# A change to a kernel

A Trainium2 kernel in raw Bass. Each change is traced through the code before it is run; then its result is given, and at the end why.

## The inputs

From the reference program:

~~~python
D_MODEL = 1024
BATCH = 1
SEQ = 256
DEPTH = 2
POOL_WINDOWS = (2, 4, 8, 16)
POOL_GROUP = 128
POOL_WIDTH = POOL_GROUP * len(POOL_WINDOWS)
ATTN_HEADS = 8
HEAD_DIM = 64
ATTN_WIDTH = ATTN_HEADS * HEAD_DIM
MOBA_BLOCK = 256
MOBA_TOPK = 3
Q_CHUNK = 64
RNN_BLOCKS = 10
RNN_BLOCK = 128
RNN_WIDTH = RNN_BLOCKS * RNN_BLOCK
RNN_CONV = 4
RG_C = 8.0
D_FF = 2816
FFN_CONV = 3
EPS = 1e-6
NEG_INF = -1e30
N_EVEN = (DEPTH + 1) // 2
N_ODD = DEPTH // 2
N_MIXERS = 2
N_SSD_LAYERS = (DEPTH + N_MIXERS - 1) // N_MIXERS
N_MLA_LAYERS = DEPTH // N_MIXERS
N_SUBLAYERS = 3
FFN_RES_WEIGHT = 0.5
NORM_EPS = 1e-6
SSD_EXPAND = 2
D_INNER = SSD_EXPAND * D_MODEL
SSD_HEAD_DIM = 64
SSD_HEADS = D_INNER // SSD_HEAD_DIM
SSD_GROUPS = 8
SSD_HEADS_PER_GROUP = SSD_HEADS // SSD_GROUPS
SSD_STATE = 128
SSD_CONV = 5
SSD_CHUNK = 128
SSD_CONV_CH = D_INNER + 2 * SSD_GROUPS * SSD_STATE
SSD_IN = D_INNER + SSD_CONV_CH + 2 * SSD_HEADS
SSD_NORM_GROUP = D_INNER // SSD_GROUPS
MLA_HEADS = 16
def setup_inputs(seed=0):
    out = dict(first_inputs(seed))
    for name, value in second_inputs(seed + 1).items():
        if name != "x":
            out[name + "_2"] = value
    return out
def setup_inputs(seed=0):
    import zlib
    import numpy as np
    out = dict(_drawn_inputs(seed))
    spreads = {}
    factors = {'pa_q_gain': 4.872,
     'pa_k_gain': 5.288,
     'rg_conv_b': 2.82,
     'rg_b_a': 8.0,
     'rg_b_x': 8.0,
     'ffn_conv_b': 4.939,
     'ssd_conv_b_2': 7.462,
     'ssd_d_2': 8.0,
     'ssd_norm_g_2': 3.054,
     'mla_q_norm_g_2': 8.0,
     'mla_kv_norm_g_2': 7.453,
     'mla_q_head_g_2': 8.0,
     'mla_k_head_g_2': 8.0}
    for name, (base, spread) in spreads.items():
        noise = np.random.default_rng([zlib.crc32(name.encode()), seed]).standard_normal(out[name].shape)
        drawn = base * np.exp(spread * noise) if base else spread * noise
        out[name] = jnp.asarray(drawn.astype(out[name].dtype))
    for name, factor in factors.items():
        out[name] = (out[name] * factor).astype(out[name].dtype)
    return out
~~~

## The kernel

This version passes the check below. Parts that the changes do not touch are left out, as marked.

~~~python
from contextlib import ExitStack
import numpy as np
import concourse.bass as bass
from concourse import mybir
F32 = mybir.dt.float32
F32R = mybir.dt.float32r
I32 = mybir.dt.int32
BF16 = mybir.dt.bfloat16
ALU = mybir.AluOpType
ACT = mybir.ActivationFunctionType
AX = mybir.AxisListType
P = 128
T = 256
# ... lines 14 to 21 left out
RNN = 10
HEADS1, HD1 = 8, 64
SSD_H, SSD_G = 32, 8
MLA_H = 16
EPS = 1e-6
DMA_SCRATCH = 8192
MASKED = -(2.0 ** 100)
STAGES = [("pa_in", 8), ("pa_out", 4), ("f0_up", 22), ("f0_down", 11),
# ... lines 30 to 34 left out
N0, _n = {}, 0
for _name, _s in STAGES:
    N0[_name] = _n
    _n += _s
NSLABS = _n
SLABS = dict(STAGES)
# ... lines 41 to 60 left out
for _name, _s in [("nmix0", 8), ("nmix1", 8), ("nffn0", 8), ("nffn1", 8), ("pool_scale", 4),
# ... lines 62 to 66 left out
                  ("snorm", 16), ("mqn", 3), ("mkn", 2), ("mqh", 1), ("mkh", 1), ("inv_freq", 1)]:
# ... lines 68 to 71 left out
for _name, _s in [("ident", 128), ("ones", 128), ("pair64", 128), ("rows96", 128),
# ... lines 73 to 84 left out
class Steps:
# ... lines 86 to 91 left out
    def wait(self, n):
        self.eng.wait_ge(self.sem, n if self.off is None else self.off + n)
    def link(self, ins):
        self.wait(self.put(ins))
# ... lines 96 to 100 left out
def plus(a, i, k):
    return a if i is None else i * k + a
def build(nc, x, slabs, par, con, tab, small, cvec, pos, wmod, out):
    with ExitStack() as ctx:
# ... lines 105 to 120 left out
        A1 = sb("A1", [P, 16, T])
        A2 = sb("A2", [P, 16, T])
        S = sb("S", [P, 4096])
        PAR = sb("PAR", [P, NPAR])
# ... lines 125 to 129 left out
        MOD = sb("MOD", [P, 2 * 72])
# ... lines 131 to 134 left out
        tiny = sb("tiny", [P, 256])
# ... lines 136 to 138 left out
        cols = sb("cols", [P, 4, 64])
# ... lines 140 to 146 left out
        EX = over("EX", [P, 2, 6, P], F32, hh_at + 16 * T * 4)
# ... lines 148 to 150 left out
        SW = A2[:, 0:12, :].rearrange("p a (b c) -> p (a b) c", c=P)
        INV = A2[:, 12:16, :]
        DIST = A1[:, 8:10, :].rearrange("p a t -> p (a t)")
        VT1 = A1[:, 10:14, :].rearrange("p (k a) t -> p k (a t)", k=2)
        VT2 = A2[:, 0:8, :].rearrange("p (k a) t -> p k (a t)", k=2)
        KPS, KR = A2[:, 8, :], A2[:, 9, :]
# ... lines 157 to 160 left out
        bank = [ctx.enter_context(nc.psum_tensor(f"bank{b}", [P, 512], F32)) for b in range(8)]
        names = """par_loaded late_loaded hi_ready lo_ready slab_used even_evacuated odd_evacuated
            x_ready h_ready pair_summed resid_ready squares_ready squares_folded sum_ready norm_ready
            diag_ready spread_ready scaled_ready xh_ready lin_ready gelu_ready first_queries vec_steps act_steps pool_steps
            identr_ready cond_ready cond_loaded mod_summed mod_taken mod_ready zero_ready
            angle_ready table_ready decay_z decay_u decay_l c4_ready
            qk_squares qk_sum qk_var qk_norm v_kept v_turned vt_ready pooled pool_mixed pool_kept
            cat_hi scores_ready shift_ready exp_ready prob_ready turn_ready turned_ready
            head_ready head_kept
# ... lines 170 to 176 stand in the diff
        q = {name: sem(name) for name in names}
        raw_loaded = [sem(f"raw_loaded{k}") for k in range(RAW)]
        mod_loaded = [sem(f"mod_loaded{k}") for k in range(2)]
        evacuated = (q["even_evacuated"], q["odd_evacuated"])
        block = ctx.enter_context(nc.Block())
        def col(name, k=0, i=None, step=0):
            at = COL[name] + k
            return PAR[:, at:at + 1] if i is None else PAR[:, bass.ds(i * step + at, 1)]
# ... lines 185 to 188 left out
        ident, ones = con_mat("ident"), con_mat("ones")
# ... lines 190 to 192 left out
        def _(sp):
# ... lines 194 to 196 left out
            def load(k, n, i=None):
                sp.wait_ge(q["lo_ready"], plus(2 * (n - RAW + 1), i, 2 * RAW))
                src = slabs[n] if i is None else slabs[i * RAW + n]
# ... lines 200 to 213 left out
        def _(pe):
            mm = nc.tensor.matmul
            def three(dst, n, j, xh, xl, start):
                k = n % SPLIT
                wh, wl = hi[:, k, j * P:(j + 1) * P], lo[:, k, j * P:(j + 1) * P]
                mm(dst, wh, xh, start=start, stop=False, skip_group_check=True)
                mm(dst, wh, xl, start=False, stop=False, skip_group_check=True)
                return mm(dst, wl, xh, start=False, stop=False, skip_group_check=True)
            def up_slab(stage, s, i=None):
                n = N0[stage] + s
                if s >= 4 or i is not None:
# ... lines 225 to 232 left out
            def first_up_slab(stage, preps):
                n = N0[stage]
# ... lines 235 to 241 left out
            def up_stage(stage, preps, between=None):
                loops = SLABS[stage] // 4 - 1 if SLABS[stage] >= 16 and between is None else 0
                first_up_slab(stage, preps)
                for s in range(1, 4 if loops else SLABS[stage]):
                    up_slab(stage, s)
                    if between is not None:
                        between(s)
                if loops:
# ... lines 250 to 252 left out
                    for s in range(4 + 4 * loops, SLABS[stage]):
                        up_slab(stage, s)
            def down_slab(stage, s, i=None):
                n = N0[stage] + s
                pe.wait_ge(q["h_ready"], plus(HID[stage] + s + 1, i, 4))
                for kk in range(2):
                    pe.wait_ge(q["lo_ready"], plus(2 * n + kk + 1, i, 8))
                    for m in range(KD):
                        if i is None:
                            xh, xl = HH[:, 2 * s + kk, :], HL[:, 2 * s + kk, :]
                        else:
                            xh = HH[:, bass.ds(i * 8 + 2 * s + kk, 1), :].rearrange("p a t -> p (a t)")
                            xl = HL[:, bass.ds(i * 8 + 2 * s + kk, 1), :].rearrange("p a t -> p (a t)")
# ... lines 266 to 272 stand in the diff
                       skip_group_check=True)
                loops = SLABS[stage] // 4 if SLABS[stage] > 8 else 0
                if loops:
                    with pe.Fori(0, loops) as i:
# ... lines 277 to 282 stand in the diff
                pe.wait_ge(q["h_ready"], HID[stage] + s + 1)
                pe.wait_ge(q["lo_ready"], 2 * n + 2)
                for m in range(KD):
                    for kk in range(2):
                        last = three(bank[4 + m // 2][:, m % 2 * T:(m % 2 + 1) * T], n, kk * KD + m,
                                     HH[:, 2 * s + kk, :], HL[:, 2 * s + kk, :], start=False)
                    if m % 2 and m < KD - 1:
                        last.then_inc(q["pair_summed"], 1)
                last.then_inc(q["slab_used"], 1)
            norms = [0]
            def norm(bank_of_sums=3):
# ... lines 294 to 297 left out
                for m in (0, 1, 6, 7):
                    if m >= 6:
                        pe.wait_ge(q["squares_ready"], 8 * k + m + 1)
                    for j in range(2):
                        last = mm(sums[:, j:j + 1], S[:, m * T + j * P:m * T + (j + 1) * P], ones[:, 0:1],
                                  start=(m == 0 and j == 0), stop=False, skip_group_check=True)
                last.then_inc(q["sum_ready"], 1)
                pe.wait_ge(q["diag_ready"], k + 1)
                mm(bank[4][:, 0:T], ones, R[:, 0:T], start=True, stop=True).then_inc(q["spread_ready"], 1)
            def attention(done, heads, query, key, value, pairs):
                def scores(h):
                    if h >= 2:
                        pe.wait_ge(q["exp_ready"], done + h - 1)
                    for j in range(2):
                        last = mm(bank[h % 2][:, j * T:(j + 1) * T], query(h, j), key(h),
                                  start=(j == 0), stop=(j == 1), skip_group_check=True)
                    last.then_inc(q["scores_ready"], 1)
                def turn(h):
# ... lines 316 to 318 left out
                    for k in range(2):
                        for j in range(2):
                            at = (h % 2) * 512 + j * T + k * P
                            last = nc.tensor.transpose(bank[2 + h % 2][:, k * T + j * P:k * T + (j + 1) * P],
                                                       S[:, at:at + P], ident)
                    last.then_inc(q["turn_ready"], 1)
                def output(h):
                    pe.wait_ge(q["turned_ready"], done + h + 1)
                    pair, row = h // 2, h % 2 * 64
                    if row == 0 and pair >= 2:
                        pe.wait_ge(q["head_kept"], pairs + pair - 1)
                    for k in range(2):
                        at = 1024 + (h % 2) * 512 + k * T
                        last = mm(bank[4 + pair % 2][row:row + 64, 0:T], value(h, k),
                                  S[:, at:at + T], start=(k == 0), stop=(k == 1), skip_group_check=True)
# ... lines 334 to 345 left out
            def qk_sum(s):
                pe.wait_ge(q["qk_squares"], s - 1)
                mm(bank[2 + s][:, :], con_mat("pair64"), S[:, (s - 2) * 512:(s - 1) * 512],
# ... lines 349 to 352 left out
            for j in range(2):
                for v in range(4):
                    last = nc.tensor.transpose(bank[2 + j][:, v * P:(v + 1) * P],
                                               VRAW[:, v, j * P:(j + 1) * P], ident)
            last.then_inc(q["v_turned"], 1)
            pe.wait_ge(q["vt_ready"], 1)
            attention(0, HEADS1,
                      lambda h, j: A1[h % 2 * 64:h % 2 * 64 + 64, h // 2, j * P:(j + 1) * P],
                      lambda h: A1[h % 2 * 64:h % 2 * 64 + 64, 4 + h // 2, :],
# ... lines 362 to 364 left out
            for g in range(4):
                last = mm(bank[6 + g // 2][:, g % 2 * T:(g % 2 + 1) * T], SW[:, g, :],
                          UP[:, 0, g, PAD:PAD + T], start=(g % 2 == 0), stop=(g % 2 == 1),
                          skip_group_check=True)
# ... lines 369 to 372 left out
            down_stage("f0_down")
            norm()
            def gates(s):
# ... lines 376 to 379 left out
                mm(bank[4 + s % 2][:, 0:T], SW[:, 4 + s, :], S[:, at:at + T], start=True, stop=False,
                   skip_group_check=True)
                mm(bank[4 + s % 2][:, T:2 * T], SW[:, 14 + s, :], S[:, at:at + T], start=False,
                   stop=True, skip_group_check=True).then_inc(q["ri_ready"], 1)
            up_stage("rg_in", 4, lambda s: gates(s - 1) if s >= 1 else None)
            gates(RNN - 1)
            down_stage("rg_out")
            norm()
            up_stage("f1_up", 5)
            down_stage("f1_down")
            norm()
            up_stage("g00_up", 6)
            down_stage("g00_down")
            norm()
            def turn_x(r):
                if r >= 4:
                    pe.wait_ge(q["xs_turned"], r - 3)
                for v in range(4):
                    last = nc.tensor.transpose(bank[4 + r % 4][:, v * P:(v + 1) * P],
                                               XS[:, r // 2 * 4 + v, r % 2 * P:(r % 2 + 1) * P], ident)
                last.then_inc(q["xs_turn"], 1)
            def ssd_between(s):
# ... lines 402 to 406 left out
                if s == 22:
                    pe.wait_ge(q["exponents_ready"], 1)
                    pe.wait_ge(q["xs_turned"], 8)
                    for v in range(4):
                        src = S[0:64, 2048 + (v // 2) * T + v % 2 * P:2048 + (v // 2) * T + v % 2 * P + P]
                        last = nc.tensor.transpose(bank[4][:, v * 64:(v + 1) * 64], src,
                                                   CN[0:64, CON["ident"]:CON["ident"] + 64])
                    last.then_inc(q["col_turn"], 1)
            up_stage("ssd_in", 7, ssd_between)
            def expo(h):
                if h >= 2:
                    pe.wait_ge(q["decay_ready"], h - 1)
                b = 2 + 2 * (h % 2)
                for d, (spans, mask) in enumerate([(((0, 0, T), (T, P, P)), 0), (((0, 0, P), (P, 0, T)), 1)]):
                    sel = identr[0:64, 32 * d + h:32 * d + h + 1].to_broadcast([64, P])
                    first = True
                    for at, t0, w in spans:
                        for part in range(2):
                            mm(bank[b + d][:, at:at + w], sel, acr[:, part, t0:t0 + w], start=first,
                               stop=False, skip_group_check=True)
                            first = False
                    for at in (0, T):
                        last = mm(bank[b + d][:, at:at + P], identr[:, :], maskr[:, mask * P:(mask + 1) * P],
                                  start=False, stop=False, skip_group_check=True)
                last.then_inc(q["expo_ready"], 1)
            def cb(g):
                if g >= 2:
                    pe.wait_ge(q["mt_ready"], 4 * (g - 1))
                for j in range(2):
                    last = mm(bank[g % 2][:, j * T:(j + 1) * T], A2[:, g, j * P:(j + 1) * P], A2[:, 8 + g, :],
                              start=(j == 0), stop=(j == 1), skip_group_check=True)
                last.then_inc(q["cb_ready"], 1)
            pe.wait_ge(q["even_evacuated"], EV0["ssd_in"] + 13)
            pe.wait_ge(q["odd_evacuated"], OD0["ssd_in"] + 12)
            pe.wait_ge(q["cols_ready"], 1)
# ... lines 442 to 469 stand in the diff
            norm()
            up_stage("g10_up", 9)
            down_stage("g10_down")
            norm()
            up_stage("mla_in", 10)
            pe.wait_ge(q["lat_kept"], 3)
            for k in range(3):
                mm(bank[4][:, 0:T], ones, S[:, k * T:(k + 1) * T], start=(k == 0), stop=False,
                   skip_group_check=True)
            for k in range(3, 5):
                mm(bank[4][:, T:2 * T], ones, S[:, k * T:(k + 1) * T], start=False, stop=False,
                   skip_group_check=True)
            mm(bank[5][:, 0:T], con_mat("rope_rows"), S[:, 5 * T:6 * T], start=True,
               stop=True).then_inc(q["lat_sum"], 1)
            pe.wait_ge(q["pe_scaled"], 1)
            mm(bank[6][:, 0:T], con_mat("rope_sum"), A1[:, 5, :], start=True,
               stop=True).then_inc(q["rope_summed"], 1)
            pe.wait_ge(q["x_ready"], 88)
            def mq_sum(u):
# ... lines 489 to 491 left out
                mm(bank[4 + u % 2][:, :], con_mat("rows96"), S[:, u % 2 * 512:u % 2 * 512 + 512],
                   start=True, stop=True).then_inc(q["mq_sum"], 1)
            for s in range(4):
                n = N0["mla_uq"] + s
# ... lines 496 to 511 left out
            def mk_sum(u):
# ... lines 513 to 517 left out
                mm(bank[4 + u % 2][:, :], CN[0:64, CON["ones"]:CON["ones"] + P],
                   S[0:64, u % 2 * 512:u % 2 * 512 + 512], start=True, stop=True).then_inc(q["mk_sum"], 1)
            for s in range(2):
                n = N0["mla_ukv"] + s
# ... lines 522 to 535 left out
            for r in range(4):
# ... lines 537 to 540 left out
                for v in range(8):
                    last = nc.tensor.transpose(bank[6 + r % 2][:, v * 64:(v + 1) * 64],
                                               A1[64:P, 8 * half + v, j * P:(j + 1) * P],
                                               CN[64:P, CON["ident"] + 64:CON["ident"] + P])
# ... lines 545 to 554 left out
            down_stage("g11_down")
        @block.scalar
        def _(act):
            f = nc.scalar.activation
            def split_hi(n, i=None):
# ... lines 560 to 564 left out
                for h in range(2):
                    at = slice(h * HALF, (h + 1) * HALF)
                    f(hi[:, n % SPLIT, at], raw[:, n % RAW, at], ACT.Copy).then_inc(q["hi_ready"], 1)
            def down_stage(stage, between={}):
                loops = SLABS[stage] // 4 if SLABS[stage] > 8 and not between else 0
                if loops:
                    with act.Fori(0, loops) as i:
                        for s in range(4):
                            split_hi(N0[stage] + s + 2, i)
                for s in range(4 * loops, SLABS[stage] - 1):
                    split_hi(N0[stage] + s + 2)
                    if s in between:
                        between[s]()
            norms = [0]
            def norm(stage, layer=0, shift=None, bank_of_sums=3, then=None):
                k = norms[0]
                norms[0] += 1
                f(tiny[:, 61:62], tiny[:, 60:61], ACT.Sqrt)
                for m, w in ((0, 2), (2, 2), (4, 2), (6, 1), (7, 1)):
                    if k:
                        act.wait_ge(q["resid_ready"], 8 * (k - 1) + m + w)
                    f(S[:, m * T:(m + w) * T], X[:, m:m + w, :].rearrange("p a t -> p (a t)"),
                      ACT.Square).then_inc(q["squares_ready"], w)
                act.wait_ge(q["sum_ready"], k + 1)
                f(tiny[:, 52:54], bank[bank_of_sums][:, 0:2], ACT.Sqrt, scale=1.0 / D,
                  bias=tiny[:, 59:60]).then_inc(q["norm_ready"], 1)
                split_hi(N0[stage] + 1)
                for kt in range(KD):
                    act.wait_ge(q["scaled_ready"], 8 * k + kt + 1)
                    if shift is None:
                        f(XH[:, kt, :], S[:, kt * T:(kt + 1) * T], ACT.Copy).then_inc(q["xh_ready"], 1)
                    else:
                        f(XH[:, kt, :], S[:, kt * T:(kt + 1) * T], ACT.Identity,
                          bias=MOD[:, 72 * layer + shift + kt:72 * layer + shift + kt + 1]).then_inc(q["xh_ready"], 1)
                if then is not None:
                    f(tiny[:, 61:62], tiny[:, 60:61], then)
            def conv_ffn(stage, layer):
                def pair(p, i=None):
                    b = p % 2
                    for side in range(2):
# ... lines 605 to 609 left out
                        for m in range(2):
                            k = 2 * p + m + 22 * side
                            last = f(S[:, b * 1024 + side * 512 + m * T:b * 1024 + side * 512 + (m + 1) * T],
                                     bank[n % 4][:, m * T:(m + 1) * T], ACT.Identity,
                                     scale=col(f"fconv{layer}", 88 + k, i, 4),
                                     bias=col(f"fconvb{layer}", k, i, 4))
# ... lines 616 to 626 left out
            def gated_ffn(stage):
                def pair(p, i=None):
# ... lines 629 to 643 left out
            def attention(done, heads, scale, scores, cat, pairs):
                def exps(h):
# ... lines 646 to 648 left out
                    for j in range(2):
                        at = h % 2 * 512 + j * T
                        last = f(S[:, at:at + T], scores(h, j), ACT.Exp, scale=scale,
                                 bias=tiny[:, h % 2 * 8 + 2 + j:h % 2 * 8 + 3 + j],
                                 accum_out=tiny[:, h % 2 * 8 + 4 + j:h % 2 * 8 + 5 + j])
                    last.then_inc(q["exp_ready"], 1)
                def keep_pair(p):
                    act.wait_ge(q["head_ready"], done + 2 * p + 2)
                    f(cat(p), bank[4 + p % 2][:, 0:T], ACT.Copy).then_inc(q["head_kept"], 1)
                exps(0)
                for h in range(heads):
# ... lines 660 to 665 left out
                    f(S[:, at:at + 512], bank[2 + h % 2][:, :], ACT.Copy).then_inc(q["turned_ready"], 1)
# ... lines 667 to 681 left out
            for s in range(8):
                split_hi(s + 2)
                act.wait_ge(q["slab_used"], s + 1)
                if s < 2:
                    if s == 0:
                        act.wait_ge(q["pool_steps"], 1)
                    f(UP[:, 0, 2 * s:2 * s + 2, PAD:PAD + T],
                      bank[s % 4][:, :].rearrange("p (a t) -> p a t", a=2), ACT.Copy).then_inc(evacuated[s % 2], 1)
                elif s < 6:
                    f(S[:, (s - 2) * 512:(s - 1) * 512], bank[s % 4][:, :],
                      ACT.Square).then_inc(q["qk_squares"], 1)
                else:
                    f(VRAW[:, 2 * (s - 6):2 * (s - 5), :],
                      bank[s % 4][:, :].rearrange("p (a t) -> p a t", a=2), ACT.Copy).then_inc(evacuated[s % 2], 1)
                if 3 <= s <= 6:
                    at = 2048 + (s - 3) * 512
                    act.wait_ge(q["qk_var"], s - 2)
                    f(S[:, at:at + 512], S[:, at:at + 512], ACT.Sqrt).then_inc(q["qk_norm"], 1)
            act.wait_ge(q["v_turned"], 1)
            for j in range(2):
                last = f(VT1[:, j, :], bank[2 + j][:, :], ACT.Copy)
# ... lines 703 to 707 left out
            for g in range(4):
                last = f(CAT1[:, g, :], bank[6 + g // 2][:, g % 2 * T:(g % 2 + 1) * T], ACT.Copy,
                         scale=col("pool_scale", g))
# ... lines 711 to 714 left out
            for s in range(3):
                split_hi(N0["pa_out"] + s + 2)
            norm("f0_up", bank_of_sums=6, then=ACT.Gelu_apprx_tanh)
            conv_ffn("f0_up", 0)
            def softplus_1():
                f(tiny[:, 20:30], col_span("lam", 10), ACT.Abs).then_inc(q["act_steps"], 1)
                act.wait_ge(q["act_steps"], 2)
                f(tiny[:, 20:30], tiny[:, 20:30], ACT.Exp, scale=-1.0).then_inc(q["decay_z"], 1)
                f(tiny[:, 50:51], col("a_log"), ACT.Exp).then_inc(q["decay_z"], 1)
            def softplus_2():
                act.wait_ge(q["decay_u"], 1)
                f(tiny[:, 40:50], tiny[:, 30:40], ACT.Ln).then_inc(q["decay_l"], 1)
            down_stage("f0_down", {3: softplus_1, 4: softplus_2})
            norm("rg_in", then=ACT.Gelu_apprx_tanh)
            def gate_tanhs(s):
                act.wait_ge(q["ri_ready"], s + 1)
                f(A1[:, s, :], bank[4 + s % 2][:, 0:T], ACT.Tanh, scale=0.5,
                  bias=c4[:, 2 * RNN + s:2 * RNN + s + 1])
                f(S[:, 512 + s % 2 * T:512 + (s % 2 + 1) * T], bank[4 + s % 2][:, T:2 * T], ACT.Tanh,
                  scale=0.5, bias=c4[:, 3 * RNN + s:3 * RNN + s + 1]).then_inc(q["it_ready"], 1)
            act.wait_ge(q["c4_ready"], 1)
            for s in range(RNN):
                n = N0["rg_in"] + s
# ... lines 738 to 742 left out
                f(S[:, s % 2 * T:(s % 2 + 1) * T], bank[n % 4][:, T:2 * T], ACT.Identity,
                  scale=col("rconv", 30 + s), bias=col("rconvb", s)).then_inc(q["lin_ready"], 1)
# ... lines 745 to 748 left out
            for s in range(RNN):
                at = 1024 + s * T
                f(S[:, at:at + T], A1[:, s, :], ACT.Tanh, scale=c4[:, s:s + 1],
                  bias=c4[:, s:s + 1]).then_inc(q["act_steps"], 1)
                act.wait_ge(q["act_steps"], 2 + RNN + s + 1)
                f(A1[:, s, :], A1[:, s, :], ACT.Exp, scale=c4[:, RNN + s:RNN + s + 1],
                  bias=c4[:, RNN + s:RNN + s + 1]).then_inc(q["rg_exp"], 1)
            for s in range(RNN):
                at = 1024 + s * T
                act.wait_ge(q["rg_arg"], s + 1)
                f(S[:, at:at + T], S[:, at:at + T], ACT.Sqrt).then_inc(q["rg_root"], 1)
            down_stage("rg_out")
            norm("f1_up", then=ACT.Gelu_apprx_tanh)
            conv_ffn("f1_up", 1)
            down_stage("f1_down")
# ... lines 764 to 769 left out
            down_stage("g00_down", {4: rope_table})
            norm("ssd_in", 0, 24, then=ACT.Silu)
            def ssd_silu(s):
                e, v = up_count("ssd_in", s)
                act.wait_ge(e, v)
                dst = (A2 if s < 8 else XS)[:, 2 * (s % 8):2 * (s % 8) + 2, :]
                f(dst, S[:, s % 2 * 512:(s % 2 + 1) * 512].rearrange("p (a t) -> p a t", a=2),
                  ACT.Silu).then_inc(q["silu_ready"], 1)
            for s in range(25):
                n = N0["ssd_in"] + s
                split_hi(n + 2)
                act.wait_ge(q["slab_used"], n + 1)
                if s < 16:
                    if s >= 2:
                        act.wait_ge(q["silu_ready"], s - 1)
                    for m in range(2):
                        last = f(S[:, s % 2 * 512 + m * T:s % 2 * 512 + (m + 1) * T],
                                 bank[n % 4][:, m * T:(m + 1) * T], ACT.Identity,
                                 scale=col("sconv", 64 + 2 * s + m), bias=col("sconvb", 2 * s + m))
# ... lines 789 to 791 left out
                elif s == 16:
                    ssd_silu(15)
                    f(S[0:64, 2048:2304], bank[n % 4][0:64, 0:T], ACT.Identity,
                      bias=PAR[0:64, COL["dt_bias"]:COL["dt_bias"] + 1]).then_inc(evacuated[0], 1)
                else:
                    f(A1[:, 2 * (s - 17):2 * (s - 16), :],
                      bank[n % 4][:, :].rearrange("p (a t) -> p a t", a=2), ACT.Silu).then_inc(evacuated[s % 2], 1)
                if s == 17:
                    act.wait_ge(evacuated[0], EV0["ssd_in"] + 9)
                    f(S[0:64, 2304:2560], S[0:64, 2048:2304], ACT.Abs).then_inc(q["act_steps"], 1)
                    act.wait_ge(q["act_steps"], 2 + 2 * RNN + 1)
                    f(S[0:64, 2304:2560], S[0:64, 2304:2560], ACT.Exp, scale=-1.0).then_inc(q["dt_z"], 1)
                if s == 18:
# ... lines 805 to 810 stand in the diff
                    act.wait_ge(q["mt_ready"], h - 1)
                b, E = 2 + 2 * (h % 2), EX[:, h % 2]
                f(E[:, 0:2, :].rearrange("p a t -> p (a t)"), bank[b][:, 0:T], ACT.Exp, bias=cols[:, 2, h:h + 1])
# ... lines 814 to 830 stand in the diff
            down_stage("ssd_out")
            norm("g01_up", 0, 48, then=ACT.Silu)
            gated_ffn("g01_up")
            down_stage("g01_down")
            act.wait_ge(q["mod_ready"], 2)
            norm("g10_up", 1, 0, then=ACT.Silu)
            gated_ffn("g10_up")
            down_stage("g10_down")
            norm("mla_in", 1, 24)
            for s in range(3):
                n = N0["mla_in"] + s
                split_hi(n + 2)
                act.wait_ge(q["slab_used"], n + 1)
                two = bank[n % 4][:, :].rearrange("p (a t) -> p a t", a=2)
                f(A1[:, 2 * s:2 * s + 2, :], two, ACT.Copy).then_inc(evacuated[s % 2], 1)
                f(S[:, 2 * s * T:2 * (s + 1) * T].rearrange("p (a t) -> p a t", a=2), two,
                  ACT.Square).then_inc(q["lat_kept"], 1)
            act.wait_ge(q["lat_var"], 1)
            f(R[:, :], R[:, :], ACT.Sqrt).then_inc(q["lat_root"], 1)
            for k in range(5):
                act.wait_ge(q["lat_scaled"], k + 1)
                f(XH[:, k, :], A1[:, k, :], ACT.Copy).then_inc(q["lat_hi"], 1)
            def mq_root(u):
                act.wait_ge(q["mq_var"], u + 1)
                at = 2048 + u % 2 * 512
                f(S[:, at:at + 512], S[:, at:at + 512], ACT.Sqrt).then_inc(q["mq_root"], 1)
            for u in range(8):
                n = N0["mla_uq"] + u // 2
# ... lines 859 to 867 left out
                f(S[:, u % 2 * 512:u % 2 * 512 + 512], src[:, :], ACT.Square)
                f(S[:, 1024 + u % 2 * 512:1536 + u % 2 * 512], src[:, :], ACT.Copy,
                  scale=col("mqh")).then_inc(q["mq_kept"], 1)
            mq_root(6)
            mq_root(7)
            def mk_root(u):
                act.wait_ge(q["mk_var"], u + 1)
                at = 2048 + u % 2 * 512
                f(S[:, at:at + 512], S[:, at:at + 512], ACT.Sqrt).then_inc(q["mk_root"], 1)
            for u in range(8):
                n = N0["mla_ukv"] + u // 4
# ... lines 879 to 888 left out
                f(S[0:64, u % 2 * 512:u % 2 * 512 + 512], src[0:64, :], ACT.Square)
                f(A1[64:P, 2 * u:2 * u + 2, :], src[64:P, :].rearrange("p (a t) -> p a t", a=2),
                  ACT.Copy).then_inc(q["mk_kept"], 1)
            mk_root(7)
            act.wait_ge(q["mk_ready"], 8)
            attention(HEADS1, MLA_H, 96 ** -0.5,
                      lambda h, j: bank[h % 2][:, j * T:(j + 1) * T],
                      lambda p: A1[:, p, :], HEADS1 // 2)
            act.wait_ge(q["head_kept"], 12)
            cat_hi(A1)
            for s in range(3):
                split_hi(N0["mla_out"] + s + 2)
            norm("g11_up", 1, 48, 6, ACT.Silu)
            gated_ffn("g11_up")
            down_stage("g11_down")
        @block.vector
        def _(dve):
            v = nc.vector
            step = Steps(dve, q["vec_steps"])
            stt = v.scalar_tensor_tensor
            def two(ap, a=2):
                return ap.rearrange("p (a t) -> p a t", a=a)
            def split_lo(n, i=None, halves=(0, 1)):
                if n >= NSLABS:
                    return
                for h in halves:
                    dve.wait_ge(q["hi_ready"], plus(2 * n + h + 1, i, 8))
                    at = slice(h * HALF, (h + 1) * HALF)
                    v.tensor_tensor(lo[:, n % SPLIT, at], raw[:, n % RAW, at],
                                    hi[:, n % SPLIT, at].bitcast(F32), ALU.subtract).then_inc(q["lo_ready"], 1)
            def down_stage(stage, between={}):
                loops = SLABS[stage] // 4 if SLABS[stage] > 8 and not between else 0
                if loops:
                    with dve.Fori(0, loops) as i:
                        for s in range(4):
                            split_lo(N0[stage] + s + 2, i)
                for s in range(4 * loops, SLABS[stage] - 2):
                    split_lo(N0[stage] + s + 2)
                    if s in between:
                        between[s]()
            def fold_squares(k):
                for pair in (1, 2):
                    dve.wait_ge(q["squares_ready"], 8 * k + 2 * pair + 2)
                    last = v.tensor_tensor(S[:, 0:2 * T], S[:, 0:2 * T], S[:, 2 * pair * T:2 * (pair + 1) * T],
                                           ALU.add)
                    if pair == 1:
                        step.link(last)
                last.then_inc(q["squares_folded"], 1)
            def residual(stage, gate=None, more=True):
                following = N0[stage] + SLABS[stage]
                if stage in HID:
                    split_lo(following, halves=(0,))
                for k in range(4):
                    if k == 3 and more:
                        fold_squares(norms[0])
                    if stage in HID:
# ... lines 945 to 947 left out
                        else:
                            dve.wait_ge(q["slab_used"], N0[stage] + SLABS[stage])
# ... lines 950 to 1011 left out
            def hidden(buf, stage, p, i=None, made=None):
# ... lines 1013 to 1017 left out
                v.tensor_tensor(hl, two(buf), hh.bitcast(F32), ALU.subtract).then_inc(q["h_ready"], 1)
            def conv_ffn(stage, layer, gelus):
                def pair(p, i=None):
# ... lines 1021 to 1053 left out
            def gated_ffn(stage):
                def gated_pair(p, i=None):
# ... lines 1056 to 1069 left out
                    v.tensor_copy(hh, two(buf)).then_inc(evacuated[1], 1)
                    e, val = up_count(stage, 2 * p + 1)
                    dve.wait_ge(e, plus(val, i, 2))
                    v.tensor_tensor(hl, two(buf), hh.bitcast(F32), ALU.subtract).then_inc(q["h_ready"], 1)
# ... lines 1074 to 1081 left out
            def attention(done, heads, scale, slopes=None):
                def maxima(h):
# ... lines 1084 to 1095 left out
                    v.tensor_scalar(t[:, 2:4], t[:, 0:2], -scale, None, ALU.mult).then_inc(q["shift_ready"], 1)
# ... lines 1097 to 1138 left out
            for s in range(8):
                split_lo(s + 2)
                if 3 <= s <= 6:
# ... lines 1142 to 1145 left out
                    v.reciprocal(S[:, at:at + 512], S[:, at:at + 512]).then_inc(q["qk_var"], 1)
# ... lines 1147 to 1173 left out
            for s in range(RNN):
                n = N0["rg_in"] + s
                split_lo(n + 2)
                dve.wait_ge(q["lin_ready"], LIN["rg_in"] + s + 1)
                for tap in (1, 2, 3):
                    zt = S[:, s % 2 * T + tap:(s % 2 + 1) * T]
                    last = stt(out=zt, in0=bank[n % 4][:, T:2 * T - tap], scalar=col("rconv", (3 - tap) * 10 + s),
# ... lines 1181 to 1187 left out
            for s in range(RNN):
                a, th, sq = A1[:, s, :], S[:, 1024 + s * T:1280 + s * T], S[:, 3584 + s % 2 * T:3840 + s % 2 * T]
                dve.wait_ge(q["rg_exp"], s + 1)
                step.link(v.tensor_tensor(sq, a, a, ALU.mult))
                stt(out=th, in0=sq, scalar=1.0, in1=th, op0=ALU.add, op1=ALU.mult).then_inc(q["rg_arg"], 1)
            dve.wait_ge(q["ix_ready"], RNN)
            for s in range(RNN):
                a, th = A1[:, s, :], S[:, 1024 + s * T:1280 + s * T]
# ... lines 1196 to 1203 left out
            down_stage("rg_out")
# ... lines 1205 to 1208 left out
            down_stage("f1_down")
# ... lines 1210 to 1212 left out
            def angles_1():
                step.link(v.tensor_copy(CS[:, :], posi[:, :]))
                step.link(v.tensor_scalar(CS[:, :], CS[:, :], col("inv_freq"), None, ALU.mult))
# ... lines 1216 to 1218 left out
            def angles_2():
                for part in TURN:
                    step.link(stt(out=CS[:, :], in0=R[:, 0:T], scalar=-part, in1=CS[:, :], op0=ALU.mult, op1=ALU.add))
# ... lines 1222 to 1227 left out
            down_stage("g00_down", {1: angles_1, 3: angles_2, 5: rope_table})
            residual("g00_down", 0)
            norm("ssd_in", 8, 24)
            for s in range(25):
                n = N0["ssd_in"] + s
                split_lo(n + 2)
                if s < 16:
                    dve.wait_ge(q["lin_ready"], LIN["ssd_in"] + s + 1)
                    marks = [0, 0]
                    for k, d in ((0, 2), (1, 1), (3, -1), (4, -2)):
                        for m in range(2):
# ... lines 1239 to 1246 left out
                            last = stt(out=zt, in0=src, scalar=col("sconv", 32 * k + 2 * s + m), in1=zt,
# ... lines 1248 to 1260 left out
                if s == 20:
# ... lines 1262 to 1265 left out
                    step.link(v.tensor_scalar(t2, y, tiny[0:64, 50:51], -1.0, ALU.mult, ALU.mult))
# ... lines 1267 to 1273 left out
            dve.wait_ge(q["col_turn"], 1)
            v.tensor_copy(cols[:, 0:2, :], bank[4][:, 0:128].rearrange("p (a t) -> p a t", a=2))
            v.tensor_scalar(cols[:, 2:4, :], bank[4][:, 128:256].rearrange("p (a t) -> p a t", a=2), -1.0, None,
                            ALU.mult).then_inc(q["cols_ready"], 1)
            dve.wait_ge(q["cols_ready"], 1)
            def gate_y(pair):
                t = S[:, 2048 + pair % 2 * T:2048 + (pair % 2 + 1) * T]
# ... lines 1281 to 1286 stand in the diff
                dve.wait_ge(q["decay_ready"], h + 1)
# ... lines 1288 to 1295 stand in the diff
                step.wait(m5)
                step.link(stt(out=E[:, 3, :], in0=E[:, 3, :], scalar=cols[:, 1, h:h + 1], in1=E[:, 5, :],
                              op0=ALU.mult, op1=ALU.add))
                if h % 4 == 0:
                    dve.wait_ge(q["cb_ready"], g + 1)
                if h >= 2:
                    dve.wait_ge(q["y_ready"], h - 1)
                v.tensor_tensor(MT[:, h % 2], E[:, 0:4, :].rearrange("p (j a) t -> p j (a t)", j=2),
                                two(bank[g % 2][:, :]), ALU.mult).then_inc(q["mt_ready"], 1)
# ... lines 1305 to 1326 stand in the diff
            modulation(1)
            down_stage("g01_down")
            residual("g01_down", 16)
            norm("g10_up", 24, 72)
            gated_ffn("g10_up")
            down_stage("g10_down")
            residual("g10_down", 24)
            norm("mla_in", 32, 96)
            for s in range(3):
                split_lo(N0["mla_in"] + s + 2)
            dve.wait_ge(q["lat_sum"], 1)
            v.tensor_scalar(R[:, 0:T], bank[4][:, 0:T], 1.0 / 384, EPS, ALU.mult, ALU.add)
            step.link(v.tensor_scalar(R[:, T:2 * T], bank[4][:, T:2 * T], 1.0 / 256, EPS, ALU.mult, ALU.add))
            v.reciprocal(R[:, :], R[:, :]).then_inc(q["lat_var"], 1)
            step.link(v.tensor_copy(KPS, bank[5][:, 0:T]))
            v5 = A1[:, 5, :]
            step.link(v.tensor_scalar(v5, v5, col("mkh"), None, ALU.mult))
            v.tensor_tensor(v5, v5, CS[:, :], ALU.mult).then_inc(q["pe_scaled"], 1)
            dve.wait_ge(q["lat_root"], 1)
            for k in range(5):
                g = col("mqn", k) if k < 3 else col("mkn", k - 3)
                rr = R[:, 0:T] if k < 3 else R[:, T:2 * T]
                stt(out=A1[:, k, :], in0=A1[:, k, :], scalar=g, in1=rr, op0=ALU.mult,
                    op1=ALU.mult).then_inc(q["lat_scaled"], 1)
            for k in range(5):
                dve.wait_ge(q["lat_hi"], k + 1)
                v.tensor_tensor(XL[:, k, :], A1[:, k, :], XH[:, k, :].bitcast(F32),
# ... lines 1354 to 1358 left out
            for u in range(8):
                if u % 2 == 0:
                    split_lo(N0["mla_uq"] + u // 2 + 2)
# ... lines 1362 to 1364 left out
                step.link(v.tensor_scalar(r, bank[4 + u % 2][:, :], 1.0 / 96, EPS, ALU.mult, ALU.add))
                v.reciprocal(r, r).then_inc(q["mq_var"], 1)
                step.link(v.tensor_tensor(two(t), two(t), over_two(CS[:, :]), ALU.mult))
                dve.wait_ge(q["mq_root"], u + 1)
                v.tensor_tensor(QH[:, 2 * u:2 * u + 2, :], two(t), two(r), ALU.mult).then_inc(q["mq_ready"], 1)
            for u in range(8):
                if u % 4 == 0:
                    split_lo(N0["mla_ukv"] + u // 4 + 2)
                r = S[:, 2048 + u % 2 * 512:2560 + u % 2 * 512]
                dve.wait_ge(q["mk_sum"], u + 1)
                step.link(v.tensor_tensor(two(r), two(bank[4 + u % 2][:, :]), over_two(KPS), ALU.add))
                step.link(v.tensor_scalar(r, r, 1.0 / 96, EPS, ALU.mult, ALU.add))
                v.reciprocal(r, r).then_inc(q["mk_var"], 1)
                dve.wait_ge(q["mk_root"], u + 1)
                stt(out=KH[0:64, 2 * u:2 * u + 2, :], in0=two(bank[u % 4][0:64, :]),
                    scalar=PAR[0:64, COL["mkh"]:COL["mkh"] + 1], in1=two(r[0:64, :]), op0=ALU.mult, op1=ALU.mult)
                v.tensor_tensor(KH[64:P, 2 * u:2 * u + 2, :], over_two(KR[64:P, :]), two(r[64:P, :]),
# ... lines 1382 to 1387 left out
            cat_lo(A1)
# ... lines 1389 to 1391 left out
            down_stage("g11_down")
            residual("g11_down", 40, more=False)
        @block.gpsimd
        def _(pool):
# ... lines 1396 to 1400 left out
            pool.dma_start(A2[:, 0:12, :].rearrange("p a t -> p (a t)"), small).then_inc(q["late_loaded"], 16)
            pool.dma_start(A2[:, 12:16, :].rearrange("p a t -> p (a t)"), tab[:, 0:4 * T]).then_inc(q["late_loaded"], 16)
# ... lines 1403 to 1424 left out
            def unit(k, n, i, layer, load):
# ... lines 1426 to 1433 left out
                dst = (modp[:, local, :] if i is None else
                       modp[:, bass.ds(i * 2 + local, 1), :].rearrange("p a s -> p (a s)"))
                g.tensor_tensor(dst, w[:, 0:16], w[:, 16:32], ALU.add).then_inc(q["mod_summed"], 1)
                if load:
                    pool.wait_ge(q["mod_summed"], plus(n + 1, i, 2))
                    src = wmod[n + 2] if i is None else wmod[i * 2 + (n + 2)]
# ... lines 1440 to 1562 left out
~~~

## The check

Each version is built for the chip and then run in the instruction-level simulator with its race detector on. The run must end, and the outputs must be finite and agree with the reference within bounds. A version can fail by a data race, a semaphore race, a deadlock, NaN or inf, wrong values, a read of memory that it has not written, or a refusal by the build. The simulator fills memory that was never written with NaN and refuses most reads of bytes that still belong to an earlier tile.

## Change 1, to the kernel above

~~~diff
--- before.py
+++ after.py
@@ -170,7 +170,7 @@
             ri_ready it_ready ix_ready rg_exp rg_arg rg_root
             silu_ready dt_kept dt_z dt_u dt_log exponents_ready xs_turn xs_turned
             col_turn cols_ready cb_ready expo_ready decay_ready mt_ready y_ready yz_ready
-            ysq_ready ysum_ready yvar_ready yroot_ready yn_ready yh_ready
+            ysq_ready ysum_ready ysum_kept yroot_ready ydiag_ready yspread_ready yn_ready yh_ready decay_made
             lat_kept lat_sum lat_var lat_root lat_scaled lat_hi pe_scaled rope_summed rope_kept
             mq_kept mq_sum mq_var mq_root mq_ready mk_kept mk_sum mk_var mk_root mk_ready
             mv_turn mv_turned out_stored""".split()
@@ -266,7 +266,7 @@
                         last = three(bank[4 + m // 2][:, m % 2 * T:(m % 2 + 1) * T], n, kk * KD + m,
                                      xh, xl, start=False)
                 return last.then_inc(q["slab_used"], 1)
-            def down_stage(stage):
+            def down_stage(stage, before=None):
                 pe.wait_ge(q["h_ready"], HID[stage] + 1)
                 for b in range(4, 8):
                     mm(bank[b][:, 0:2], zero[:, :], zero[:, 0:2], start=True, stop=False,
@@ -277,6 +277,8 @@
                         for s in range(4):
                             down_slab(stage, s, i)
                 for s in range(4 * loops, SLABS[stage] - 1):
+                    if before is not None:
+                        before(s)
                     down_slab(stage, s)
                 s = SLABS[stage] - 1
                 n = N0[stage] + s
@@ -442,28 +444,39 @@
             pe.wait_ge(q["identr_ready"], 1)
             cb(0)
             expo(0)
+            expo(1)
+            def group_sums(g, b):
+                pe.wait_ge(q["ysq_ready"], g + 1)
+                for k in range(2):
+                    for j in range(2):
+                        at = g % 2 * 512 + k * T + j * P
+                        last = mm(bank[b][:, T + j:T + j + 1], S[:, at:at + P], ones[:, 0:1],
+                                  start=(k == 0 and j == 0), stop=(k == 1), skip_group_check=True)
+                return last
             for h in range(SSD_H):
-                if h + 1 < SSD_H:
-                    expo(h + 1)
+                if h + 2 < SSD_H:
+                    expo(h + 2)
                 if h % 4 == 0 and h // 4 + 1 < SSD_G:
                     cb(h // 4 + 1)
-                pe.wait_ge(q["mt_ready"], h + 1)
                 pair, row = h // 2, h % 2 * 64
                 if row == 0 and pair >= 2:
                     pe.wait_ge(q["yz_ready"], pair - 1)
+                if row == 0 and pair % 2 and pair >= 3:
+                    group_sums((pair - 3) // 2, 6 + pair % 2)
+                pe.wait_ge(q["mt_ready"], h + 1)
                 for j in range(2):
                     last = mm(bank[6 + pair % 2][row:row + 64, 0:T], XST[:, j, pair, row:row + 64],
                               MT[:, h % 2, j, :], start=(j == 0), stop=(j == 1), skip_group_check=True)
                 last.then_inc(q["y_ready"], 1)
-            for g in range(SSD_G):
-                pe.wait_ge(q["ysq_ready"], g + 1)
-                for k in range(2):
-                    last = mm(bank[g // 2][:, g % 2 * T:(g % 2 + 1) * T], ones,
-                              S[:, (2 * g + k) * T:(2 * g + k + 1) * T], start=(g % 2 == 0 and k == 0),
-                              stop=(k == 1), skip_group_check=True)
-                if g % 2:
-                    last.then_inc(q["ysum_ready"], 1)
-            down_stage("ssd_out")
+            group_sums(SSD_G - 1, 6).then_inc(q["ysum_ready"], 1)
+            def spread(g):
+                pe.wait_ge(q["ydiag_ready"], g + 1)
+                if g >= 4:
+                    pe.wait_ge(q["yn_ready"], g - 3)
+                mm(bank[g % 4][:, 0:T], ones, A2[:, g, :], start=True, stop=True).then_inc(q["yspread_ready"], 1)
+            for g in range(4):
+                spread(g)
+            down_stage("ssd_out", lambda s: spread(s + 4) if s < 4 else None)
             norm()
             up_stage("g01_up", 8)
             down_stage("g01_down")
@@ -805,6 +818,10 @@
                     act.wait_ge(q["dt_u"], 1)
                     f(S[0:64, 2816:3072], S[0:64, 2560:2816], ACT.Ln).then_inc(q["dt_log"], 1)
             act.wait_ge(q["cols_ready"], 1)
+            def group_squares(g):
+                act.wait_ge(q["yz_ready"], 2 * g + 2)
+                f(S[:, g % 2 * 512:(g % 2 + 1) * 512].rearrange("p (a t) -> p a t", a=2),
+                  A1[:, 2 * g:2 * g + 2, :], ACT.Square).then_inc(q["ysq_ready"], 1)
             for h in range(SSD_H):
                 act.wait_ge(q["expo_ready"], h + 1)
                 if h >= 2:
@@ -814,17 +831,16 @@
                 f(E[:, 3, :], bank[b][:, T:T + P], ACT.Exp, bias=cols[:, 3, h:h + 1])
                 f(E[:, 4, :], bank[b + 1][:, 0:P], ACT.Exp, bias=cols[:, 2, 32 + h:33 + h])
                 f(E[:, 2:6:3, :], bank[b + 1][:, P:3 * P].rearrange("p (a t) -> p a t", a=2), ACT.Exp,
-                  bias=cols[:, 3, 32 + h:33 + h]).then_inc(q["decay_ready"], 1)
-            for g in range(SSD_G):
-                act.wait_ge(q["yz_ready"], 2 * g + 2)
-                if g == 0:
-                    act.wait_ge(q["yz_ready"], 16)
-                f(S[:, 2 * g * T:2 * (g + 1) * T].rearrange("p (a t) -> p a t", a=2),
-                  A1[:, 2 * g:2 * g + 2, :], ACT.Square).then_inc(q["ysq_ready"], 1)
-            for b in range(4):
-                act.wait_ge(q["yvar_ready"], b + 1)
-                v = A2[:, 2 * b:2 * b + 2, :]
-                f(v, v, ACT.Sqrt).then_inc(q["yroot_ready"], 1)
+                  bias=cols[:, 3, 32 + h:33 + h]).then_inc(q["decay_made"], 1)
+                act.wait_ge(q["decay_made"], h + 1)
+                f(E[:, 1, :], E[:, 1, :], ACT.Copy, scale=cols[:, 0, h:h + 1])
+                f(E[:, 2, :], E[:, 2, :], ACT.Copy, scale=cols[:, 1, 32 + h:33 + h]).then_inc(q["decay_ready"], 1)
+                if h % 4 == 2 and h >= 6:
+                    group_squares((h - 6) // 4)
+            group_squares(SSD_G - 1)
+            f(tiny[:, 61:62], tiny[:, 60:61], ACT.Sqrt)
+            act.wait_ge(q["ysum_kept"], 1)
+            f(tiny[:, 80:96], tiny[:, 64:80], ACT.Sqrt, scale=1.0 / 256, bias=tiny[:, 59:60]).then_inc(q["yroot_ready"], 1)
             for g in range(SSD_G):
                 act.wait_ge(q["yn_ready"], g + 1)
                 f(HH[:, 2 * g:2 * g + 2, :], A1[:, 2 * g:2 * g + 2, :], ACT.Copy).then_inc(q["yh_ready"], 1)
@@ -1281,6 +1297,8 @@
                 dve.wait_ge(q["y_ready"], 2 * pair + 2)
                 step.link(stt(out=t, in0=XS[:, pair, :], scalar=col("skip", pair),
                               in1=bank[6 + pair % 2][:, 0:T], op0=ALU.mult, op1=ALU.add))
+                if pair % 2 and pair >= 3:
+                    v.tensor_copy(tiny[:, 61 + pair:63 + pair], bank[6 + pair % 2][:, T:T + 2])
                 v.tensor_tensor(A1[:, pair, :], A1[:, pair, :], t, ALU.mult).then_inc(q["yz_ready"], 1)
             for h in range(SSD_H):
                 E, g = EX[:, h % 2], h // 4
@@ -1288,8 +1306,6 @@
                 a = v.tensor_scalar(E[:, 4, :], E[:, 4, :], cols[:, 0, 32 + h:33 + h], None, ALU.mult)
                 m4 = step.put(a)
                 m5 = step.put(v.tensor_scalar(E[:, 5, :], E[:, 5, :], cols[:, 1, 32 + h:33 + h], None, ALU.mult))
-                v.tensor_scalar(E[:, 1, :], E[:, 1, :], cols[:, 0, h:h + 1], None, ALU.mult)
-                v.tensor_scalar(E[:, 2, :], E[:, 2, :], cols[:, 1, 32 + h:33 + h], None, ALU.mult)
                 step.wait(m4)
                 stt(out=E[:, 0, :], in0=E[:, 0, :], scalar=cols[:, 0, h:h + 1], in1=E[:, 4, :],
                     op0=ALU.mult, op1=ALU.add)
@@ -1305,22 +1321,36 @@
                 if h % 2 == 0 and h:
                     gate_y(h // 2 - 1)
             gate_y(15)
-            for b in range(4):
-                r = A2[:, 2 * b:2 * b + 2, :]
-                dve.wait_ge(q["ysum_ready"], b + 1)
-                step.link(v.tensor_scalar(r, two(bank[b][:, :]), 1.0 / 256, EPS, ALU.mult, ALU.add))
-                v.reciprocal(r, r).then_inc(q["yvar_ready"], 1)
-            for g in range(SSD_G):
-                dve.wait_ge(q["yroot_ready"], g // 2 + 1)
-                for k in (2 * g, 2 * g + 1):
-                    last = stt(out=A1[:, k, :], in0=A1[:, k, :], scalar=col("snorm", k), in1=A2[:, g, :],
-                               op0=ALU.mult, op1=ALU.mult)
-                last.then_inc(q["yn_ready"], 1)
-            for g in range(SSD_G):
+            dve.wait_ge(q["ysum_ready"], 1)
+            v.tensor_copy(tiny[:, 78:80], bank[6][:, T:T + 2]).then_inc(q["ysum_kept"], 1)
+            dve.wait_ge(q["yroot_ready"], 1)
+            step.link(v.reciprocal(tiny[:, 96:112], tiny[:, 80:96]))
+            def diagonal(g):
+                for j in range(2):
+                    last = v.tensor_scalar(A2[:, g, j * P:(j + 1) * P], ident,
+                                           tiny[:, 96 + 2 * g + j:97 + 2 * g + j], None, ALU.mult)
+                last.then_inc(q["ydiag_ready"], 1)
+            def group_rest(g):
                 dve.wait_ge(q["yh_ready"], g + 1)
                 v.tensor_tensor(HL[:, 2 * g:2 * g + 2, :], A1[:, 2 * g:2 * g + 2, :],
                                 HH[:, 2 * g:2 * g + 2, :].bitcast(F32), ALU.subtract).then_inc(q["h_ready"], 1)
-            down_stage("ssd_out")
+            diagonal(0)
+            diagonal(1)
+            for g in range(SSD_G):
+                if g + 2 < SSD_G:
+                    diagonal(g + 2)
+                dve.wait_ge(q["yspread_ready"], g + 1)
+                for k in (2 * g, 2 * g + 1):
+                    last = stt(out=A1[:, k, :], in0=A1[:, k, :], scalar=col("snorm", k), in1=bank[g % 4][:, 0:T],
+                               op0=ALU.mult, op1=ALU.mult)
+                last.then_inc(q["yn_ready"], 1)
+                if g:
+                    group_rest(g - 1)
+                if g == 4:
+                    split_lo(N0["ssd_out"] + 2)
+            group_rest(SSD_G - 1)
+            for s in range(1, SLABS["ssd_out"] - 2):
+                split_lo(N0["ssd_out"] + s + 2)
             residual("ssd_out", 8)
             norm("g01_up", 16, 48)
             gated_ffn("g01_up")
~~~

### Trace

1. The diff, hunk by hunk.
 - Names: `yvar_ready` goes; `ysum_kept`, `ydiag_ready`, `yspread_ready` and `decay_made` arrive; `yroot_ready` stays.
 - PE `down_stage`: a `before(s)` hook ahead of each non-final, non-looped `down_slab`.
 - PE head loop: `expo` runs two heads ahead; `group_sums` writes columns T and T+1 of bank 7 (bank 6 for the last group); `spread` writes banks 0 to 3 from `A2[:, g, :]`; spreads 4 to 7 sit inside `down_stage("ssd_out", ...)`.
 - Act: `group_squares` inside the head loop writes `S[:, 0:1024]` by halves; two `Copy` scalings of `E[:, 1]` and `E[:, 2]` move here from DVE; one Sqrt goes from `tiny[:, 64:80]` to `tiny[:, 80:96]`.
 - DVE `gate_y`: copies two bank columns to `tiny[:, 61+pair:63+pair]`.
 - DVE head loop: two `tensor_scalar` removed.
 - DVE tail: `diagonal`, `group_rest`, a split of one slab at `g == 4`, and the remaining splits in place of `down_stage("ssd_out")`.

2. Does `expo(h+2)` overwrite a bank that Act still reads? `expo(h)` waits `decay_ready >= h - 1`, so `expo(2)` waits for 1, which is head 0 finished; banks 2 and 3 are then free. For `expo(31)` the wait is 30, which is head 29, the last user of banks 4 and 5. `expo(1)` is issued before the loop without a wait and has fresh banks by parity. Act head h waits `mt_ready >= h - 1`, DVE head h-2 waits `y_ready >= h - 3`, and PE has issued those y matmuls before iteration h. No cycle arises here.

3. Are the moved scalings ordered? The four Exps end with `decay_made`; Act waits `decay_made >= h + 1`, then scales `E[:, 1]` and `E[:, 2]` with `decay_ready` on the last. DVE waits `decay_ready >= h + 1` before its products. The scale operands are `[P, 1]` columns of `cols`, legal for ACTIVATE. This closes.

4. Can `group_squares(g)` overwrite squares still being summed? It waits `yz_ready >= 2g + 2`, so `gate_y(2g+1)` is done, which needed `y_ready >= 4g + 4`. On PE the y matmuls of pair 2g+1 follow `group_sums(g-1)`. For g = 2: pair 5 follows `group_sums(1)`, so half 0, read by sums 0, is free. For g = 7, sums 6 precede pair 15. Whether `MT` or `acr` overlays `S[:, 0:1024]` is decided by lines left out; no fault is claimed.

5. Does `group_sums` disturb y in bank 7? For pair 3, PE first waits `yz_ready >= 2`, so `gate_y(1)` has read bank 7. Its first matmul has `start`, and the Trainium skill says that this clears the bits of the whole bank on the written quadrants, not the data. The j=1 column then overwrites, and k=1 accumulates into both. The later y matmul with `start` clears bits again, leaving the finished sums as data. `gate_y(3)` copies them to `tiny[:, 64:66]`; `gate_y(15)` writes `76:78`; the last group writes `78:80`. All 16 columns are written before the Sqrt, which waits `ysum_kept`.

6. Does the PE wait for `ysq_ready` deadlock inside the loop? At PE h = 6, `group_sums(0)` needs `group_squares(0)`, issued by Act after head 6. Head 6 needs `expo(6)`, issued at PE h = 4, and `mt_ready >= 5`; the squares need `gate_y(1)`, which DVE runs at h = 4 with `y_ready >= 4`. All precede PE h = 6. This closes.

7. Spread arithmetic: `diagonal(g)` puts the reciprocal root of token p on the diagonal; `ones` times it broadcasts the value to every partition. `A2` was last read by `cb(7)`, issued on PE before the matmul that increments `ysum_ready`, which DVE awaits. PE spreads 0 to 3 need `ydiag_ready` 1 to 4; DVE makes diagonals 0 and 1 first, 2 at g = 0 and 3 at g = 1. `spread(4)` waits `yn_ready >= 1` and diagonal 4, made at g = 2. `down_stage` first waits for one `h_ready`, given by `group_rest(0)` at g = 1. No cycle there.

8. Does the split in the middle of the DVE group loop have its input? With n0 = `N0["ssd_out"]`, the line is `if g == 4: split_lo(N0["ssd_out"] + 2)`. `split_lo` waits `hi_ready >= 2 * n + h + 1`, so its first wait is for 2*n0 + 5.
 Count `hi_ready`, two per slab. In the `ssd_in` loop Act issues `split_hi(n + 2)` for s = 0 to 24. The last covers `N0["ssd_in"] + 26`, which is n0 + 1 with 25 slabs. So `hi_ready` stands at 2*(n0 + 2) = 2*n0 + 4, one short.

9. Where does Act issue `split_hi(n0 + 2)`? In `act.down_stage("ssd_out")`, first trip: `split_hi(N0[stage] + s + 2)` at s = 0 (or its looped form). That call follows the loop `for g in range(SSD_G): act.wait_ge(q["yn_ready"], g + 1)` with the HH copies. The call directly follows the hunk's last line; the new Act code in the head loop and before the HH loop holds no `split_hi`. Hence slab n0 + 2 gets its high half only after `yn_ready` has reached 8.

10. Run DVE to that point. Each g increments `yn_ready` once. At g = 4 the multiplies finish, `yn_ready` = 5, `group_rest(3)` runs on `yh_ready >= 4`, and then DVE waits for `hi_ready >= 2*n0 + 5`. Act copies groups 0 to 4 into HH and then waits `yn_ready >= 6`. That increment comes from DVE at g = 5, behind the blocked wait on the same in-order queue.

11. Can another engine break the ring? `hi_ready` is incremented only by Act's `split_hi`, and `yn_ready` only by the DVE group loop. PE progress supplies `yspread_ready` and `slab_used`, which neither side of the ring awaits. DVE waits for Act and Act for DVE, on every schedule. The old order had all `yn_ready` increments before any split for `ssd_out`, so it had no such ring.

12. After that point: the remaining splits, s = 1 to `SLABS - 3`, cover the same slabs as the old DVE `down_stage`, so no count is missing.

13. Weighing: the arithmetic, banks and the head pipeline close on the printed lines. The unseen overlays of S and the unseen uses of `tiny[:, 64:112]` remain only possible doubts. The ring of step 10 is certain. The forecast is a hang in the `ssd_out` normalisation, with DVE at g = 4 waiting on `hi_ready` and Act waiting on the sixth `yn_ready`.

Verdict before the run: it deadlocks (chance of passing: 3 in 100).

### Result

The version deadlocked.

~~~text
DeadlockException: Deadlock detected!
simulate(): machine quiescent with 55 timeline(s) still parked — deadlock:
  core 0 I-12895: parked on SemWait { wait: SyncWait { sync_type: semaphore, id: 185, ant_name: Some("yn_ready"), wait_mode: sem_ge_imm, wait_value: Some(6), wait_reg: None }, receive_overhead_ns: 8 }
  core 0 I-16305: parked on SemWait { wait: SyncWait { sync_type: semaphore, id: 102, ant_name: Some("hi_ready"), wait_mode: sem_ge_imm, wait_value: Some(307), wait_reg: None }, receive_overhead_ns: 7 }
[cut]
~~~

## Trying a fix

Steps 8 to 10 found this ring. DVE's I-16305 waits `hi_ready` 307, so n0 is 151; Act's I-12895 waits `yn_ready` 6. The message is cut after these. The split cannot move behind the loop: `spread(7)` follows `down_slab(2)`, so Act must supply slab n0 + 2 earlier.

~~~diff
--- before.py
+++ after.py
@@ -845,5 +845,8 @@
                 act.wait_ge(q["yn_ready"], g + 1)
                 f(HH[:, 2 * g:2 * g + 2, :], A1[:, 2 * g:2 * g + 2, :], ACT.Copy).then_inc(q["yh_ready"], 1)
-            down_stage("ssd_out")
+                if g == 4:
+                    split_hi(N0["ssd_out"] + 2)
+            for s in range(1, SLABS["ssd_out"] - 1):
+                split_hi(N0["ssd_out"] + s + 2)
             norm("g01_up", 0, 48, then=ACT.Silu)
             gated_ffn("g01_up")
~~~

Act reaches the new `split_hi` on `yn_ready` 5, which DVE gives before its split. If the left-out lines make it wait for slab n0's release, PE needs only `h_ready` from `group_rest(0)`, `spread(4)` and earlier splits, so no ring returns. Starting the remaining loop at 1 keeps every slab split once. The main risk is a hidden race in left-out overlays of S or uses of `tiny[:, 64:112]`; the counts themselves close. Chance of passing: 77 in 100.

The patched version passed the check.

The pass confirms that the ring is gone; the version was not run on a chip. The patch cures it: Act supplies the split between its copies of groups 4 and 5 and keeps the early DVE split. It gives up Act's `down_stage` call for a plain loop. The DVE split could move behind its group loop only if `spread(7)` were also issued before `down_slab(2)`.

## Why change 1 failed

The rule comes from the code: a wait may not stand before an increment that the awaited increment itself needs, on queues that the Trainium skill's page on PSUM calls strict FIFO. Before the change DVE gave every `yn_ready` increment ahead of the splits of `down_stage("ssd_out")`, and no spread stood between the down slabs. A chip would hang too: the same semaphores and in-order queues close the ring.

The trace in hindsight. The forecast was right, by the real cause; steps 8 to 10 decided it, and they hold. Step 11 is too wide in one clause: the old order also split the `ssd_out` slabs 151 and 152 in the `ssd_in` loop, as step 8 counts, and only the splits from 153 on came after all `yn_ready` increments. Step 4 left open the overlays of `S[:, 0:1024]`, and step 13 the uses of `tiny[:, 64:112]`, both resting on left-out lines; the patched version keeps those accesses and passed, so the simulator finds no fault there. No second fault showed.

To carry over. When a wait is moved earlier in an engine's in-order queue, count the semaphore it waits on and find where the producer issues that increment; if it lies behind a wait for an increment that now follows the moved wait, the two queues lock.
